# A change to a kernel

A Trainium2 kernel in raw Bass. Each change is traced through the code before it is run; then its result is given, and at the end why.

## The inputs

From the reference program:

~~~python
D_MODEL = 1024
BATCH = 1
SEQ = 512
DEPTH = 2
CTX_LEN = 256
GRID_W = 64
N_MOD = 9
ATTN_WIDTH = 512
CONV_WIDTH = 256
FOURIER_WIDTH = 256
MIX_WIDTH = ATTN_WIDTH + CONV_WIDTH + FOURIER_WIDTH
N_HEADS = 4
HEAD_DIM = 64
V_DIM = 2 * HEAD_DIM
QK_WIDTH = N_HEADS * 2 * HEAD_DIM
V_WIDTH = N_HEADS * V_DIM
ATTN_IN = 2 * QK_WIDTH + V_WIDTH
CONV_IN = 2 * CONV_WIDTH
IN_WIDTH = ATTN_IN + CONV_IN + FOURIER_WIDTH
CONV_K = 31
FOURIER_GROUPS = 4
FOURIER_GDIM = FOURIER_WIDTH // FOURIER_GROUPS
D_FF = 2816
ROPE_BASE = 10000.0
ROT_AXIS = HEAD_DIM // 2
Q_BLOCK = 128
EPS = 1e-6
kernel_name = "hybrid_diffattn_conformer_fnet_macaron_dit"
~~~

The reference program's inputs, by name, type and shape:

~~~text
x: float32 [1, 512, 1024]
c: float32 [1, 1024]
ctx: float32 [1, 256, 1024]
c_ctx: float32 [1024]
w_ada: float32 [2, 1024, 9216]
b_ada: float32 [2, 9216]
g_ffn1: float32 [2, 1024]
g_mix: float32 [2, 1024]
g_ffn2: float32 [2, 1024]
w_ffn1_gate: float32 [2, 1024, 2816]
w_ffn1_up: float32 [2, 1024, 2816]
w_ffn1_down: float32 [2, 2816, 1024]
w_ffn2_gate: float32 [2, 1024, 2816]
w_ffn2_up: float32 [2, 1024, 2816]
w_ffn2_down: float32 [2, 2816, 1024]
w_in: float32 [2, 1024, 2304]
lambda_q1: float32 [2, 64]
lambda_k1: float32 [2, 64]
lambda_q2: float32 [2, 64]
lambda_k2: float32 [2, 64]
g_subln: float32 [2, 128]
w_dw: float32 [2, 31, 256]
b_dw: float32 [2, 256]
g_conv_ln: float32 [2, 256]
b_conv_ln: float32 [2, 256]
w_pw: float32 [2, 256, 256]
b_pw: float32 [2, 256]
w_fourier: float32 [2, 256, 256]
b_fourier: float32 [2, 256]
w_out: float32 [2, 1024, 1024]
g_final: float32 [1024]
~~~

## The kernel

This version passes the check below. Parts that the changes do not touch are left out, as marked.

~~~python
import itertools
import math
from contextlib import ExitStack
import numpy as np
import concourse.bass as bass
from concourse import mybir
DEPTH = 2
D = 1024
LAT, CTX = 512, 256
TOK = LAT + CTX
KD = D // 128
FF = 2816
GW = 256
NG = FF // GW
HEADS = 4
HD = 64
# ... lines 17 to 28 left out
LINE = HALF + LAT + HALF + CTX + HALF
BOTH = ((0, LAT), (LAT, CTX))
ONLY_LAT = ((0, LAT),)
C_LAT = HALF
C_CTX = HALF + LAT + HALF
# ... lines 34 to 62 left out
PIECES = ((0, LAT, 0), (LAT, CTX, 1), (0, LAT // 2, 0), (LAT // 2, LAT // 2, 0))
def seg_order(q):
    return (1, 0) if len(segs_of(q)) == 2 else (3, 2)
def tokens_of(f):
    return sum(n for _, n in segs_of((0, 2, 3, 5)[f]))
# ... lines 68 to 75 left out
    return [(s, j) for s in seg_order(q) for j in range(KD)]
def out_order(l):
    first, second = seg_order(3 * l + 2)
    return [(v, s) for v in range(2) for s in range(len(mix_segs(l)))] + [(2, first), (3, first), (2, second), (3, second)]
def mix_segs(l):
# ... lines 81 to 99 stand in the diff
def attention_steps(l):
    return range(EARLY_UNITS, len(units_of(l)) + O_LAG)
def late_units(l):
    n = len(units_of(l))
    return range(attention_steps(l)[-1] - OT_LAG + 1, n, 2)
def pair_turned(l, i):
    u = i - OT_LAG
    return u - 1 if 0 < u < len(units_of(l)) and u % 2 else None
def units_before(l):
    return sum(len(units_of(x)) for x in range(l))
def segs_before(l):
    return sum(len(mix_segs(x)) for x in range(l))
def last_unit(l, h, s):
    return max(i for i, u in enumerate(units_of(l)) if u[:2] == (h, s))
OUT_ORDER = (2, 3, 0, 1)
class Plan:
    def __init__(self):
        self.n = 0
        self.bank = 0
        self.uses = [0] * 8
        self.slots = {}
        self.tiles = []
        self.raw = {}
        self.split = {}
# ... lines 124 to 133 left out
    def slot(self, key, bank=None):
        if bank is None:
            bank = self.bank
            self.bank = (bank + 1) % 8
        self.slots[key] = (self.n, bank, self.uses[bank])
        self.n += 1
        self.uses[bank] += 1
    def tile(self, key, split=True):
        self.raw[key] = len(self.tiles)
        self.tiles.append(key)
# ... lines 144 to 146 left out
        self.split[key] = self.nsplit
# ... lines 148 to 156 left out
    def occupants(self):
        held = [None] * CHUNKS
        for key, (at, n) in self.place.items():
            last = [held[c % CHUNKS] for c in range(at, at + n)]
            last = [self.lastuse[k] for k in last if k is not None]
            self.prior[key] = max(last, key=lambda slot: self.slots[slot][0]) if last else None
# ... lines 163 to 166 left out
    def ada(self, blocks):
        for kind in ("ada", "adaT"):
            for n, b in enumerate(blocks):
                self.slot((kind, 0, b), (self.bank + n) % 8)
    def first_ada(self):
# ... lines 172 to 180 left out
        for n, key in enumerate((("ada", 0, 1), ("adaT", 0, 1), ("ada", 0, 3), ("adaT", 0, 3))):
            self.slot(key, (self.bank + 4 + n) % 8)
    def halved_tile(self, w, f, g):
        self.tile((w, f, g), split=False)
# ... lines 185 to 190 left out
    def halved(self, w, f, g):
        banks = {}
        for n, p in enumerate(LAST_PRODUCTS if (w, g) == ("U", NG - 1) else PRODUCTS):
            key = (w + "p", f, g, p)
            self.slot(key, banks.get({2: 1, 3: 5, 4: 7}.get(p)))
            banks[p] = self.slots[key][1]
# ... lines 197 to 209 left out
    def side(self, f, n, ahead):
        if n in SIDE_GROUPS[f]:
            self.slot(("side", f, n), (self.bank + ahead) % 8)
# ... lines 213 to 218 left out
        after = (1, 3, 4, 6)[f]
# ... lines 220 to 269 left out
    def score(self, l, i):
        self.slots[("score", l, i)] = (self.n, None, None)
        self.n += 1
    def mix(self, l):
        ms = mix_segs(l)
        ns = len(ms)
        nt = sum(n for _, n in ms) // 128
# ... lines 277 to 295 left out
        for v in range(2):
            self.tile(("V", l, v))
            for t in range(TOK // 128):
                self.slot(("V", l, v, t))
            self.used(("V", l, v), ("V", l, v, TOK // 128 - 1))
        self.tile(("four", l))
        for t in range(nt):
            self.slot(("X", l, t))
# ... lines 304 to 310 stand in the diff
        if l == MIX_SIDE[0] // 2:
            place("side", *MIX_SIDE)
        for s in range(ns):
            place("mean", l, s)
        for j in range(2):
# ... lines 316 to 331 left out
        u = units_of(l)
        self.before_att.append(list(self.uses))
# ... lines 334 to 346 left out
        self.bank = 0
# ... lines 348 to 371 left out
def trunk(nc, a):
    F, R = mybir.dt.float32, mybir.dt.float32r
    ALU, ACT, AX = mybir.AluOpType, mybir.ActivationFunctionType, mybir.AxisListType
    plan = Plan()
    ctx = ExitStack()
    with ctx:
# ... lines 378 to 385 left out
        xT = sb("xT", [128, KD, TOK])
        h_at = used[0]
        h_hi = sb("h_hi", [128, KD, TOK], R)
        h_lo_at = used[0]
        h_lo = sb("h_lo", [128, KD, TOK], R)
# ... lines 391 to 407 left out
        nb = sb("nb", [128, 2, 2])
        sums_at = used[0]
        sums = sb("sums", [128, 2, 2])
        rs = sb("rs", [128, 2, 2])
        warm = sb("warm", [128, 1])
        S3 = 4 * TOK
        E = (used[0] + 31) // 32 * 32
        N = E + 16 * S3
        sqsum = at("sqsum", [128, TOK], F, N)
        std = at("std", [128, TOK], F, N + S3)
        w_sum = at("w_sum", [128, 3, CHUNK], F, N + 2 * S3)
        sq = at("sq", [128, 2, TOK], F, N + 2 * S3)
        def block_buffers(f):
# ... lines 421 to 423 left out
            slots = lambda k, dt, offset: at(f"{k}_{name}", [128, 4, n // 2], dt, offset)
# ... lines 425 to 457 left out
        xnat = at("xnat", [128, TOK // 128, D], F, E)
        part = at("part", [128, 2, 512], F, N + 6 * S3 + 8192)
        kT = at("kT", [128, HEADS, TOK], F, E)
        qT = at("qT", [128, HEADS, TOK], F, E + 4 * S3)
        vN = at("vN", [128, TOK // 128, QKW], F, E + 8 * S3)
        rope_c = at("rope_c", [128, LAT], F, E + 12 * S3)
        rope_s = at("rope_s", [128, LAT], F, E + 12 * S3 + 4 * LAT)
        small_tables = at("small_tables", [128, TILE], F, E + 12 * S3 + 8 * LAT)
        xN = at("xN", [128, TOK // 128, CONVW], F, N)
# ... lines 467 to 469 left out
        e0 = [at(f"e0_{i}", [128, TOK], F, N + offset) for i, offset in enumerate((2 * S3, 3 * S3, 0))]
        zT = at("zT", [128, 2, TOK], F, h_lo_at)
        f_odd = at("f_odd", [128, 2, TOK // 2], F, h_lo_at + 2 * S3)
        fold = [at(f"fold{l}", [128, LAT // 128, LAT], F, w_hi_at + 4 * CHUNK * (plan.place[("fold", l)][0] % CHUNKS))
                for l in range(DEPTH)]
        fT = at("fT", [128, 2, TOK], F, N)
        krope = at("krope", [128, LAT], F, N)
        csq = at("csq", [128, 2, TOK], F, h_at + 4 * S3)
        diag = at("diag", [128, TOK // 128, 128], F, h_at)
        pT = at("pT", [128, 2, TOK // 128, 128], F, h_lo_at)
        e1 = [at(f"e1_{i}", [128, TOK], F, offset) for i, offset in enumerate((E + 12 * S3, N + 8 * S3))]
# ... lines 481 to 493 left out
        a_lo = at("a_lo", [128, HEADS, TOK], R, E + 4 * S3)
        onat = at("onat", [128, LAT // 128, D], F, E)
        rstd_col = at("rstd_col", [128, LAT // 128], F, E + 8 * S3)
        sq_last = at("sq_last", [128, 2, 3, LAT // 2], F, N + 2 * S3)
        std_col = at("std_col", [128, LAT // 128], F, E + 8 * S3 + 32)
        gain_row = at("gain_row", [128, D // 2], F, N + 8 * S3)
        gain_diag = at("gain_diag", [128, KD // 2, 128], F, N + 8 * S3 + 2 * D)
        ps = ctx.enter_context(nc.psum_tensor("ps", [128, 8, 512], F))
        pflat = ps[:].rearrange("p b n -> p (b n)")
        def sem(name):
            return ctx.enter_context(nc.semaphore(name))
        products = sem("products")
# ... lines 506 to 552 left out
        cs_done = sem("cs_done")
        q_ready = sem("q_ready")
        pool_step = sem("pool_step")
        diag_ready = sem("diag_ready")
        osq_done = sem("osq_done")
# ... lines 558 to 563 stand in the diff
        lam_dot = sem("lam_dot")
        lam_exp = sem("lam_exp")
        pad_zeroed = sem("pad_zeroed")
        block = ctx.enter_context(nc.Block())
        rounds = [PAIRS]
# ... lines 569 to 575 left out
        def number(key):
            return plan.slots[key][0] + 1
        def freed(key):
            return plan.slots[key][2] + 1
        def wait_products(eng, key, g=None, it=None):
            eng.wait_ge(products, number(key) if g is None else lin(number, key, g, it))
        def wait_bank(pe, key, g=None, it=None):
            k0 = key if g is None else key(g)
            use = plan.slots[k0][2]
            if use or it is not None:
                pe.wait_ge(bank_free[plan.slots[k0][1]], use if g is None else lin(lambda k: plan.slots[k][2], key, g, it))
        def wait_freed(eng, key, g=None, it=None):
            k0 = key if g is None else key(g)
            eng.wait_ge(bank_free[plan.slots[k0][1]], freed(key) if g is None else lin(freed, key, g, it))
        def bank_of(key):
            return plan.slots[key][1]
        def pt(key, n=512):
            return ps[:, plan.slots[key][1], 0:n]
# ... lines 594 to 603 left out
        def in_ring(w, key):
            at_, n = plan.place[key]
            return w[:, CHUNK * (at_ % CHUNKS):CHUNK * (at_ % CHUNKS + n)]
# ... lines 607 to 637 left out
        def hcount(q, j, s):
            i = seg_order(q).index(s)
# ... lines 640 to 642 left out
        def sqcount(q, s, j):
            return 16 * q + square_order(q).index((s, j)) + 1
        def addcount(q, s, j):
            o = square_order(q)
            last = ADDED if q == 3 * DEPTH else KD
            return 14 * q + sum(1 for x in o[:o.index((s, j)) + 1] if 0 < x[1] < last)
# ... lines 649 to 655 left out
        def side_number(key):
            return side_list.index(key)
# ... lines 658 to 660 left out
        def side_ops(key):
            return KD * sum(streams(k) for k in side_list[:side_number(key)])
# ... lines 663 to 665 left out
        def load_sizes(key):
            dst = raw_of(key)
            k = key[0]
            l = key[1]
            d8 = dst[:].rearrange("p (k n) -> p k n", k=KD)
            if k == "conv":
                c = key[2]
                out = []
                for i, at_ in enumerate((1536 + 128 * c, 1536 + 256 + 128 * c)):
                    out.append((a["w_in"][l, :, at_:at_ + 128].rearrange("(k p) n -> p k n", p=128),
                                d8[:, :, 128 * i:128 * i + 128]))
                return out
            if k == "out":
                at_, src = 256 * key[2], a["w_out"]
            else:
                at_ = {"four": 2048, "V": 1024, "K": 512, "Q": 0}[k] + (256 * key[2] if k != "four" else 0)
                src = a["w_in"]
# ... lines 683 to 707 left out
        def _(sp):
            def load_tokens(t, landed):
                src = a["x"][0, 128 * t:128 * t + 128, :] if t < 4 else a["ctx"][0, 128 * (t - 4):128 * (t - 4) + 128, :]
                sp.dma_start(xnat[:, t, :], src).then_inc(landed, 16)
# ... lines 712 to 714 left out
            for src, dst in ((a["vecc"], vstage[0:3 * KD, 2, :]), (a["sel"], sel[:])):
                sp.dma_start(dst, src).then_inc(cond_landed, 16)
            for t in range(4):
                load_tokens(t, x_landed)
            def load_ada(b, half):
                src = a["w_ada"][0, 512 * half:512 * half + 512, 512 * b:512 * b + 512]
                sp.dma_start(ada_buf[(b, half)][:].rearrange("p (k n) -> p k n", k=4),
                             src.rearrange("(k p) n -> p k n", p=128)).then_inc(ada_landed[(b, half)], 16)
# ... lines 723 to 725 left out
            def load_vectors():
                for src, dst in ((a["vec0"], vstage[0:NROW, 0, :]), (a["vec1"], vstage[0:NROW, 1, :])):
                    sp.dma_start(dst, src).then_inc(const_landed, 16)
                sp.dma_start(tapstage[:], a["vecw"]).then_inc(taps_landed, 16)
            def load_lambdas():
                src = a["lams"].broadcast_to((128, DEPTH * 4 * HD))
                sp.dma_start(lamv[:].rearrange("p l i n -> p (l i n)"), src).then_inc(lam_landed, 16)
# ... lines 733 to 743 left out
            def load(key):
# ... lines 745 to 749 left out
                for i, (src, dst) in enumerate(pairs):
                    sp.dma_start(dst, src).then_inc(raw_landed[plan.raw[key] % RAWS], 16)
# ... lines 752 to 762 left out
            def side(f, n, ks, it=None):
# ... lines 764 to 766 left out
                for k in ks:
# ... lines 768 to 772 left out
                    src = a["w_ada"][l, 128 * k:128 * k + 128, 512 * b:512 * b + 512] if it is None \
                        else a["w_ada"][l, 128 * k:128 * k + 128, col]
                    sp.dma_start(side_raw[k % 2][:], src).then_inc(side_landed[k % 2], 16)
# ... lines 776 to 808 left out
            def load_rope(l):
                wait_products(sp, ("d", 2 * l, NG - 1, KD - 1, last_slots(2 * l)[1]))
                for dst, name in ((rope_c[:], "rope_cos"), (rope_s[:], "rope_sin")):
                    sp.dma_start(dst, a[name]).then_inc(rope_landed, 16)
            def load_small(l):
                if l == 0:
                    sp.dma_start(dft[:], a["dft_groups"]).then_inc(dft_landed, 16)
                for i, src in enumerate((a["w_pw"][l, :, :], a["w_fourier"][l, :, :], a["dft_fold_ctx"])):
                    sp.dma_start(small_tables[:, 512 * i:512 * i + 512].rearrange("p (k n) -> p k n", k=2),
                                 src.rearrange("(k p) n -> p k n", p=128)).then_inc(small_landed, 16)
# ... lines 819 to 934 left out
        VECTORS = ((NROW, vstage[:, 0, :]), (NROW, vstage[:, 1, :]), (128, tapstage[:]), (3 * KD, vstage[:, 2, :]))
        mm = nc.tensor.matmul
# ... lines 937 to 943 left out
        def _(pe):
# ... lines 945 to 948 left out
            def stat(q, s):
# ... lines 950 to 952 left out
                mm(pt(("stat", q, s), n), ones[:], sqsum[:, o:o + n], start=True, stop=True).then_inc(products, 1)
            def stat_column(q, s):
# ... lines 955 to 958 left out
                for t in range(n // 128):
                    out = ps[:, bank_of(("stat", q, s)), t:t + 1]
                    at_ = slice(o + 128 * t, o + 128 * t + 128)
# ... lines 962 to 966 left out
            def ada_block(b):
                key = ("ada", 0, b)
                wait_bank(pe, key)
                for k in range(KD):
# ... lines 971 to 973 left out
                    src = ada_buf[home][:].rearrange("p (k n) -> p k n", k=4)
# ... lines 975 to 1035 left out
            def ffn(f):
# ... lines 1037 to 1041 left out
                def halved(w, g, it=None):
# ... lines 1043 to 1047 left out
                    for n, p in enumerate(LAST_PRODUCTS if (w, g) == ("U", NG - 1) else PRODUCTS):
                        wait_split(lambda x: (w, f, x, p), g, it)
                        if (w, g) == ("G", 2) and p in T_ORDER:
                            pe.wait_ge(t_ready, 4 * f + T_ORDER.index(p) + 1)
# ... lines 1052 to 1172 left out
            def rows(key, slots):
                wait_split(key)
                wh, wl = wk(key, KD)
                for t, slot in slots:
# ... lines 1177 to 1201 left out
            def turn_o(l, u):
                wait_bank(pe, ("OT", l, u))
                pe.wait_ge(o_scaled, units_before(l) + u + 2)
                for v in range(2):
                    last = nc.tensor.transpose(ps[:, bank_of(("OT", l, u)), 128 * v:128 * v + 128], onorm[:, (u + v) % 8, :], ident[:])
                last.then_inc(products, 1)
            def mix(l):
# ... lines 1209 to 1217 left out
                for v in range(2):
                    rows(("V", l, v), [(t, ("V", l, v, t)) for t in range(TOK // 128)])
                rows(("four", l), [(t, ("X", l, t)) for t in range(sum(n for _, n in ms) // 128)])
# ... lines 1221 to 1223 left out
                for v, s in out_order(l):
# ... lines 1225 to 1229 left out
                    for slots in ((outs,) if v == 0 else ((x,) for x in outs)):
                        for slot, _ in slots:
                            wait_bank(pe, slot)
                        for i, k in enumerate(order):
# ... lines 1234 to 1243 left out
                            for slot, col in slots:
# ... lines 1245 to 1248 left out
                        if slots[0][0] == ("out", l, 4, seg_order(q + 1)[1]):
                            stat(q + 1, seg_order(q + 1)[0])
            def fourier(l):
                ms = mix_segs(l)
                ns = len(ms)
                nt = sum(n for _, n in ms) // 128
# ... lines 1255 to 1257 left out
                def conv_mean():
                    pe.wait_ge(acc_ready, 2 * (l + 1))
                    for s, (o, n) in enumerate(ms):
                        ao = 0 if s == 0 else C_CTX - HALF
                        wait_bank(pe, ("mean", l, s))
                        for c in range(2):
                            last = mm(pt(("mean", l, s), n), ones[:], acc[:, c, ao:ao + n], start=(c == 0), stop=(c == 1))
                        last.then_inc(products, 1)
                def conv_var():
                    pe.wait_ge(csq_done, before + 2 * ns)
                    wait_bank(pe, ("var", l))
                    for t in range(nt):
                        for c in range(2):
                            last = mm(ps[:, bank_of(("var", l)), t:t + 1], csq[:, c, 128 * t:128 * t + 128], ones[:, 0:1],
                                      start=(c == 0), stop=(c == 1), skip_group_check=True)
                    last.then_inc(products, 1)
                def conv_spread():
                    pe.wait_ge(diag_ready, sum(n for x in range(l) for _, n in mix_segs(x)) // 128 + nt)
                    for s, (o, n) in enumerate(ms):
                        wait_bank(pe, ("cb", l, s))
                        for i in range(n // 128):
                            last = mm(ps[:, bank_of(("cb", l, s)), 128 * i:128 * i + 128], ones[:], diag[:, o // 128 + i, :],
                                      start=True, stop=True, skip_group_check=True)
                        last.then_inc(products, 1)
                def point_wise():
                    for p in range(2):
                        for s, (o, n) in enumerate(ms):
                            ao = 0 if s == 0 else C_CTX - HALF
                            wait_bank(pe, ("pw", l, p, s))
                            pe.wait_ge(cs_done, before + 2 * s + 2)
                            for c in range(2):
# ... lines 1289 to 1295 stand in the diff
                    side_product(MIX_SIDE[0], lambda x: x, MIX_SIDE[1])
                conv_mean()
                pe.wait_ge(dft_landed, 16)
                pe.wait_ge(small_landed, 48 * (l + 1))
                pe.wait_ge(fold_landed, 16 * (l + 1))
                wait_freed(pe, ("X", l, nt - 1))
                wait_freed(pe, ("X", l, nt - 2))
                for j in range(2):
                    for s, (o, n) in enumerate(ms):
# ... lines 1305 to 1307 left out
                        for k in range(nk):
                            table = fold[l][:, k, :] if s == 0 else small[:, 2, k, :]
                            last = mm(pt(key, n), xN[:, o // 128 + k, 128 * j:128 * j + 128], table,
# ... lines 1311 to 1315 left out
                for j in range(2):
                    for s, (o, n) in enumerate(ms):
# ... lines 1318 to 1320 left out
                        for i, x in enumerate((slice(0, m), slice(m, n))):
                            last = mm(ps[:, bank_of(key), x], dft[:, i, :], zT[:, j, o + x.start:o + x.stop],
# ... lines 1323 to 1326 left out
                for p in range(2):
                    for s, (o, n) in enumerate(ms):
                        key = ("Fo", l, p, s)
                        wait_bank(pe, key)
                        for j in range(2):
                            wait_freed(pe, ("F", l, j, s))
                            last = mm(pt(key, n), small[:, 1, j, 128 * p:128 * p + 128], fT[:, j, o:o + n],
                                      start=(j == 0), stop=(j == 1))
                        last.then_inc(products, 1)
# ... lines 1336 to 1342 stand in the diff
                    wait_freed(pe, ("K", l, h, 1))
                if need:
# ... lines 1345 to 1362 stand in the diff
                        turn_o(l, pair_turned(l, i))
                    if i < len(us):
                        score(l, i)
                    def turn_p(half):
# ... lines 1367 to 1369 left out
                        if half == 0:
                            pe.wait_ge(p_ready, u_before + u + 1)
                        for n, k in enumerate(range(3 * half, 3 * half + 3) if us[u][1] == 0 else range(2)):
                            last = nc.tensor.transpose(ps[:, 6, 128 * n:128 * n + 128], e0[u % 3][:, 128 * k:128 * k + 128], ident[:])
# ... lines 1374 to 1376 left out
                    if 0 <= i - O_LAG < len(us):
# ... lines 1378 to 1382 left out
                        for k in ks:
                            last = mm(ps[:, 7, 0:128], pT[:, u % 2, k if s == 0 else k - 4, :],
# ... lines 1385 to 1388 left out
                pe.wait_ge(exp_done, 2 * (u_before + len(us)))
            def turn_vector(i):
                wait_bank(pe, ("vec", i))
                n, src = VECTORS[i]
                nc.tensor.transpose(ps[:, bank_of(("vec", i)), 0:n], src[0:n], ident[0:n, 0:n]).then_inc(products, 1)
            pe.wait_ge(ident_landed, 16)
            for s in (1, 0):
                o, n = BOTH[s]
                pe.wait_ge(ctx_landed if s else x_landed, 16 * (n // 128))
                for j in range(KD):
                    key = ("xin", s, j)
                    wait_bank(pe, key)
                    for t in range(n // 128):
                        last = nc.tensor.transpose(ps[:, bank_of(key), 128 * t:128 * t + 128],
# ... lines 1403 to 1414 left out
            for i, t in enumerate(OUT_ORDER):
                if i == 1:
                    stat_column(3 * DEPTH, seg_order(3 * DEPTH)[1])
                for half in range(2):
                    key = ("xout", t, half)
                    wait_bank(pe, key)
                    for k in range(HK):
                        j = HK * half + k
                        wait_freed(pe, ("d", 2 * DEPTH - 1, NG - 1, j, seg_order(3 * DEPTH)[i // 2]))
                        out, x = ps[:, bank_of(key), 128 * k:128 * k + 128], xT[:, j, 128 * t:128 * t + 128]
                        if half == 0:
                            last = nc.tensor.transpose(out, x, ident[:])
                        else:
                            last = mm(out, x, gain_diag[:, k, :], start=True, stop=True, skip_group_check=True)
# ... lines 1429 to 1437 left out
        def _(act):
            steps = [0]
            def split(key, g=None, it=None):
                k0 = key if g is None else key(g)
                wait_landed(act, key, g, it)
                if plan.prior[k0] is not None:
                    prior = lambda k: number(plan.prior[k])
                    act.wait_ge(products, prior(k0) if g is None else lin(prior, key, g, it))
                act_fn(in_ring(w_hi, k0), raw_of(k0)[:], ACT.Copy).then_inc(w_hi_done, 1)
# ... lines 1447 to 1491 left out
            def ffn(f, nxt):
# ... lines 1493 to 1495 left out
                def taken(w, p, dst, g, it=None):
                    key = lambda x: (w + "p", f, x, p)
                    wait_products(act, key, g, it)
                    act_fn(dst, pt(key(g), n_half), ACT.Copy).then_inc(bank_free[bank_of(key(g))], 1)
# ... lines 1500 to 1517 left out
                def hid_high(g, it=None):
# ... lines 1519 to 1522 left out
                    for c in range(2):
# ... lines 1524 to 1529 left out
                        src = sil if g == 1 else pair_prod[g % 2]
                        act_fn(pair_hi[g % 2][:, 2 * c:2 * c + 2, :], src[:, 2 * c:2 * c + 2, :], ACT.Copy).then_inc(hid_hi_done, 1)
# ... lines 1532 to 1559 left out
                def parts(w, ps_, g, it=None):
                    for p in ps_:
                        split_part(w, f, p, g, it)
                def pair(x, it=None):
# ... lines 1564 to 1573 left out
                    else:
                        parts("D", (0, 1), x - 1, it)
                        gate_taken(5, x, it)
                        parts("D", (2, 3), x - 1, it)
                    gate_corner(x, it)
                    parts("U", (1, 6), x, it)
                    gate_rest(x, it)
                    parts("U", (5, 7, 2, 3, 4), x, it)
                    if last:
                        parts("D", range(4), x)
# ... lines 1584 to 1594 left out
                    parts("G", (1, 6, 5, 7, 2), y, it)
                    up_taken(1, x, it)
                    parts("G", (3, 4), y, it)
                    up_taken(5, x, it)
                    parts("U", (1, 6, 5, 7), y, it)
                    hid_high(x, it)
                    gate_taken(1, y, it)
                    parts("U", (2, 3), y, it)
                    gate_taken(5, y, it)
                    parts("U", (4,), y, it)
                    parts("G", (1,), z, it)
                    gate_corner(y, it)
                    parts("G", (6, 5), z, it)
                    gate_rest(y, it)
                    parts("G", (7,), z, it)
                    up_taken(1, y, it)
                    parts("G", (2, 3), z, it)
                    up_taken(5, y, it)
                    parts("G", (4,), z, it)
                    parts("D", (0, 1, 2), x, it)
# ... lines 1615 to 1617 left out
                parts("G", (1, 6, 5, 7), 2)
                std_silu(1, 1)
                hid_high(1)
                parts("G", (2, 3, 4), 2)
                parts("D", (0, 1, 2), 0)
# ... lines 1623 to 1650 left out
            def mix(l):
                ms = mix_segs(l)
                ns = len(ms)
                def copy(key, dst, n, scale=1.0):
                    wait_products(act, key)
                    act_fn(dst, pt(key, n), ACT.Copy, scale=scale).then_inc(bank_free[bank_of(key)], 1)
                nt = sum(n for _, n in ms) // 128
# ... lines 1658 to 1663 left out
                def queries(h):
                    for s, (o, n) in enumerate(ms):
                        copy(("Q", l, h, s), qT[:, h, o:o + n], n, HD ** -0.5)
                split(("conv", l, 0))
                for h in range(HEADS):
                    copy(("K", l, h, 1), kT[:, h, LAT:TOK], CTX)
                for h in (0, 1):
                    copy(("K", l, h, 0), kT[:, h, 0:LAT], LAT)
                split(("conv", l, 1))
                for h in (2, 3):
                    copy(("K", l, h, 0), kT[:, h, 0:LAT], LAT)
# ... lines 1675 to 1683 left out
                    queries(h)
                split(("four", l))
                for v in range(2):
                    for t in range(TOK // 128):
# ... lines 1688 to 1694 stand in the diff
                    k0, n = 3 * half, 3 if us[u][1] == 0 else 2
                    act_fn(pT[:, u % 2, k0:k0 + n, :], ps[:, 6, 0:128 * n].rearrange("p (k n) -> p k n", k=n),
# ... lines 1697 to 1711 stand in the diff
                    wait_freed(act, ("O", l, u))
                    if u_before + u >= 2:
                        act.wait_ge(osq_done, u_before + u - 1)
                    act_fn(ojunk[:, u % 2, :], onorm[:, u % 8, :], ACT.Square, accum_out=osq[:, u % 8:u % 8 + 1]).then_inc(osq_done, 1)
# ... lines 1716 to 1721 left out
                for t in range(nt):
                    copy(("X", l, t), xN[:, t, :], 256)
                for st in range(2):
                    exponent(0, st)
# ... lines 1726 to 1737 left out
                for st in range(2):
                    exponent(1, st)
                copy_z(1)
                for j in range(2):
                    for s, (o, n) in enumerate(ms):
                        key, m = ("F", l, j, s), n // 2
                        wait_products(act, key)
                        act_fn(f_odd[:, j, o // 2:o // 2 + m - 1], ps[:, bank_of(key), m + 1:n], ACT.Copy).then_inc(odd_copied, 1)
# ... lines 1746 to 1766 left out
                for i in range(EARLY_UNITS, len(us) + OT_LAG):
# ... lines 1768 to 1772 left out
                        copy_p(i - T_LAG, 0)
                    if i < len(us):
                        exponent(i, 0)
                    if 0 <= i - T_LAG < len(us) and us[i - T_LAG][1] == 0:
# ... lines 1777 to 1784 stand in the diff
                root_table()
                for j in range(4):
                    square(q, second, j)
                    square(q, first, j)
# ... lines 1789 to 1802 left out
            def take_vector(i, dst):
                wait_products(act, ("vec", i))
                act_fn(dst, ps[:, bank_of(("vec", i)), 0:VECTORS[i][0]], ACT.Copy).then_inc(bank_free[bank_of(("vec", i))], 1)
# ... lines 1806 to 1847 left out
        dve_ = nc.vector
        tt, stt = dve_.tensor_tensor, dve_.scalar_tensor_tensor
        @block.vector
        def _(dve):
# ... lines 1852 to 1859 left out
            def split(key, g=None, it=None):
                k0 = key if g is None else key(g)
                dve.wait_ge(w_hi_done, high_number(key) if g is None else lin(high_number, key, g, it))
                tt(in_ring(w_lo, k0), raw_of(k0)[:], in_ring(w_hi, k0).bitcast(F), ALU.subtract).then_inc(w_split, 1)
            def over_rms(q, s):
                o, n = PIECES[s][:2]
                wait_freed(dve, ("stat", q, s))
                step(dve_.reciprocal(rstd[:, o:o + n], std[:, o:o + n]))
# ... lines 1868 to 1884 left out
            def ada(blocks):
                for b in blocks:
                    key = ("adaT", 0, b)
                    wait_products(dve, key)
                    dve_.tensor_copy(mod[:, 0, 4 * b:4 * b + 4, :],
                                     ps[:, bank_of(key), 0:8].rearrange("p (j v) -> p j v", v=2)).then_inc(bank_free[bank_of(key)], 1)
# ... lines 1891 to 1938 left out
            def side_column(f, n, it=None):
# ... lines 1940 to 1948 left out
                at_ = 4 * b if it is None else it * 8 + 4 * b
                dve_.tensor_copy(mod[:, l, bass.ds(at_, 4), 0:vs],
                                 side_col[:, 0:4 * vs, 0].rearrange("p (v j) -> p j v", v=vs)).then_inc(side_done, 1)
            def ffn(f, nxt):
# ... lines 1953 to 2003 left out
                def bank_add(w, p, out, src, g, it=None):
                    key = lambda x: (w + "p", f, x, p)
                    dst = block_of(w, g)
                    wait_products(dve, key, g, it)
                    tt(dst[:, out, :], pt(key(g), n_half), dst[:, src, :], ALU.add).then_inc(bank_free[bank_of(key(g))], 1)
# ... lines 2009 to 2011 left out
                def corner(w, g, it=None):
# ... lines 2013 to 2016 left out
                    dst = block_of(w, g)
                    tt(dst[:, 3, :], dst[:, 3, :], dst[:, 1, :], ALU.add).then_inc(corner_done, 1)
# ... lines 2019 to 2062 left out
                def hid_low(g, it=None):
                    for c in range(2):
                        dve.wait_ge(hid_hi_done, lin(lambda x: hid_number(f, x, c), lambda x: x, g, it))
                        x = slice(2 * c, 2 * c + 2)
                        src = sil if g == 1 else pair_prod[g % 2]
                        tt(pair_lo[g % 2][:, x, :], src[:, x, :], pair_hi[g % 2][:, x, :].bitcast(F), ALU.subtract)\
                            .then_inc(hid_ready, 1)
                def half_add(x, js, it=None):
                    for j in js:
                        halves = ((0, n_half, 0),), ((n_half, LAT - n_half, 0), (LAT, CTX, 1))
                        for half, pieces in enumerate(halves if down_parts(f) == 2 else (((0, LAT, 0),),)):
                            key = lambda y: ("d", f, y, j, half)
                            wait_products(dve, key, x, it)
                            for o, n, v in pieces:
                                at_ = o - n_half * half
# ... lines 2078 to 2247 left out
            def inverse_rms(s):
                t, nt = PIECES[s][0] // 128, PIECES[s][1] // 128
                wait_freed(dve, ("stat", 3 * DEPTH, s))
                dve_.reciprocal(rstd_col[:, t:t + nt], std_col[:, t:t + nt]).then_inc(rstd_ready, 1)
# ... lines 2252 to 2262 left out
            def mix(l):
                ms = mix_segs(l)
                ns = len(ms)
                n_line = LAT if ns == 1 else LAT + HALF + CTX
# ... lines 2267 to 2271 left out
                for c in range(2):
                    for at0 in (0, C_LAT + LAT, C_CTX + CTX)[:ns + 1]:
                        step(dve_.memset(yline[:, c, at0:at0 + HALF], 0.0))
                def rotate(x, h, done, before):
                    step(dve_.stream_shuffle(krope[:], x[:, h, 0:LAT], SWAP))
                    settle()
                    step(tt(krope[:], krope[:], rope_s[:], ALU.mult))
                    step(tt(x[:, h, 0:LAT], x[:, h, 0:LAT], rope_c[:], ALU.mult))
                    settle()
                    tt(x[:, h, 0:LAT], x[:, h, 0:LAT], krope[:], ALU.add).then_inc(done, 1)
                def rotate_k(h):
# ... lines 2283 to 2285 left out
                    rotate(kT, h, k_ready, HEADS * l + h)
                def rotate_q(h):
# ... lines 2288 to 2293 left out
                    rotate(qT, h, q_ready, HEADS * l + h)
# ... lines 2295 to 2304 left out
                def tap(c, i):
                    w = wdw[:, 62 * l + 2 * i + c:62 * l + 2 * i + c + 1]
                    src = yline[:, c, i:i + n_line]
                    if i == 0:
# ... lines 2309 to 2311 left out
                        last_tap[c] = step(dve_.tensor_scalar(acc[:, c, 0:n_line], src, w, vcol[:, l, b0 + c:b0 + c + 1],
# ... lines 2313 to 2315 left out
                    ins = stt(out=acc[:, c, 0:n_line], in0=src, scalar=w, in1=acc[:, c, 0:n_line], op0=ALU.mult, op1=ALU.add)
# ... lines 2317 to 2354 left out
                us = units_of(l)
                u_before = units_before(l)
# ... lines 2357 to 2360 left out
                    col = ROW[name][0] + p
                    dve.wait_ge(mix_hi_done, before + p * ns + s + 1)
                    stt(out=h_lo[:, chunk0 + p, o:o + n], in0=pt(key, n), scalar=vcol[:, l, col:col + 1],
                        in1=h_hi[:, chunk0 + p, o:o + n].bitcast(F), op0=ALU.add, op1=ALU.subtract)\
                        .then_inc(bank_free[bank_of(key)], 1)
# ... lines 2366 to 2379 stand in the diff
                    c, n = ratio[:, i % 8:i % 8 + 1], TOK if s == 0 else CTX
                    step(dve_.reciprocal(rs[:, i % 2, 1:2], esum[:, i % 16, 1:2]))
                    settle()
                    step(dve_.tensor_scalar(c, rs[:, i % 2, 1:2], esum[:, i % 16, 0:1], neglam[:, l:l + 1], ALU.mult, ALU.mult))
# ... lines 2384 to 2386 left out
                def unfold(j):
                    for s, (o, n) in enumerate(ms):
                        key, m = ("F", l, j, s), n // 2
                        dve.wait_ge(odd_copied, 2 * segs_before(l) + ns * j + s + 1)
                        bank = ps[:, bank_of(key), :]
                        even, odd = bank[:, 1:m], f_odd[:, j, o // 2:o // 2 + m - 1]
                        out = fT[:, j, o:o + n]
                        dve_.tensor_copy(out[:, 0:n:m], bank[:, 0:m + 1:m])
# ... lines 2395 to 2434 left out
                def take_o(u):
                    wait_products(dve, ("O", l, u))
                    dve_.tensor_copy(onorm[:, u % 8, :], ps[:, 7, 0:128]).then_inc(bank_free[7], 1)
                def head_low(u):
                    h, s, t = us[u]
                    o = ms[s][0] + 128 * t
                    dve.wait_ge(head_hi_done, (u_before + u) // 2 + 1)
# ... lines 2442 to 2444 left out
                for i in range(EARLY_UNITS, len(us) + OT_LAG):
                    if pair_turned(l, i) is not None:
                        head_low(pair_turned(l, i))
                    if i < len(us):
                        maximum(i)
                    if 1 <= i <= len(us):
# ... lines 2451 to 2458 stand in the diff
                    wait_products(dve, key)
                    stt(out=xT[:, j, o:o + n], in0=pt(key, n), scalar=gate[:, l, 1, j, v:v + 1], in1=xT[:, j, o:o + n],
                        op0=ALU.mult, op1=ALU.add).then_inc(bank_free[bank_of(key)], 1)
                q = 3 * l + 2
# ... lines 2463 to 2481 left out
            dve_.memset(cpad[:], 0.0).then_inc(pad_zeroed, 1)
            def take_tokens(s):
                o, n = BOTH[s]
                for j in range(KD):
                    key = ("xin", s, j)
                    wait_products(dve, key)
                    dve_.tensor_copy(xT[:, j, o:o + n], pt(key, n)).then_inc(bank_free[bank_of(key)], 1)
            def lambda_dots():
                dve.wait_ge(lam_landed, 16)
                for l in range(DEPTH):
                    for i in range(2):
# ... lines 2493 to 2495 left out
                        ins = dve_.reduce_sum(lamw[:, 2 * l + i:2 * l + i + 1], lamp[:], AX.X)
# ... lines 2497 to 2500 left out
            def lambdas():
                dve.wait_ge(lam_exp, 1)
                for l in range(DEPTH):
                    step(tt(neglam[:, l:l + 1], lamw[:, 2 * l + 1:2 * l + 2], lamw[:, 2 * l:2 * l + 1], ALU.subtract))
                    settle()
                    step(dve_.tensor_scalar(neglam[:, l:l + 1], neglam[:, l:l + 1], -LAM_INIT[l], None, ALU.add))
                    wait_freed(dve, ("vec", l))
                    g0 = ROW["g_subln"][0]
                    step(dve_.tensor_scalar(gsub[:, l:l + 1], vcol[:, l, g0:g0 + 1], 1.0 - LAM_INIT[l], None, ALU.mult))
# ... lines 2510 to 2540 left out
def shape_tables():
# ... lines 2542 to 2549 left out
    both = np.zeros((128, 2, 128), np.float32)
    for g in range(2):
        both[64 * g:64 * g + 64, 0, 64 * g:64 * g + 64] = cd
        both[64 * g:64 * g + 64, 1, 64 * g:64 * g + 64] = -sd
    rot = HD // 2
    inv = (10000.0 ** (-np.arange(0, rot, 2, dtype=np.float32) / np.float32(rot))).astype(np.float32)
    t = np.arange(LAT)
    pos = np.stack([t // GRID_W, t % GRID_W]).astype(np.float32)
    rc, rsn = np.zeros((128, LAT), np.float32), np.zeros((128, LAT), np.float32)
# ... lines 2559 to 2566 left out
    return {"dft_fold": folded(LAT), "dft_fold_ctx": folded(CTX), "dft_groups": both,
# ... lines 2568 to 2589 left out
~~~

## The check

Each version is built for the chip and then run in the instruction-level simulator with its race detector on. The run must end, and the outputs must be finite and agree with the reference within bounds. A version can fail by a data race, a semaphore race, a deadlock, NaN or inf, wrong values, a read of memory that it has not written, or a refusal by the build. The simulator fills memory that was never written with NaN and refuses most reads of bytes that still belong to an earlier tile.

## Change 1, to the kernel above

~~~diff
--- before.py
+++ after.py
@@ -81,19 +81,15 @@
     return BOTH if l < DEPTH - 1 else ONLY_LAT
 def units_of(l):
     return [(h, s, t) for h in range(HEADS) for s in range(len(mix_segs(l))) for t in range(mix_segs(l)[s][1] // 128)]
-def score_slots(l):
-    out, n, busy_until = [], 0, [0, 0, 0]
-    for i, (h, s, t) in enumerate(units_of(l)):
-        mine = [(n + k) % 3 for k in range(2 if s == 0 else 1)]
-        if i != EARLY_UNITS - 2:
-            n += len(mine)
-        out.append((mine, max(busy_until[x] for x in mine)))
-        for k, x in enumerate(mine):
-            busy_until[x] = 2 * i + (k + 1 if s == 0 else 2)
+def score_sets(l):
+    out, last = [], {}
+    for i in range(len(units_of(l))):
+        mine = 0 if i < EARLY_UNITS else (i + 1) % 2
+        out.append((mine, 2 * last[mine] + 2 if mine in last else 0))
+        last[mine] = i
     return out
-def maxima_before(l, i):
-    return sum(2 if s == 0 else 1 for x in range(l) for h, s, t in units_of(x)) \
-        + sum(2 if s == 0 else 1 for h, s, t in units_of(l)[:i])
+def latents_before(l, i):
+    return sum(s == 0 for x in range(l) for h, s, t in units_of(x)) + sum(s == 0 for h, s, t in units_of(l)[:i])
 T_LAG, O_LAG, OT_LAG = 2, 3, 9
 EARLY_UNITS = 2
 BATCH = 4
@@ -304,7 +300,7 @@
         self.used(("four", l), ("X", l, nt - 1))
         self.hold(("fold", l), TILE // CHUNK)
         self.before_scores.append(list(self.uses))
-        banks = itertools.cycle(range(4, 8))
+        banks = itertools.cycle(range(3, 8))
         def place(*key):
             self.slot(key, next(banks))
         self.score(l, 0)
@@ -558,6 +554,7 @@
         o_scaled = sem("o_scaled")
         head_hi_done = sem("head_hi_done")
         max_done = sem("max_done")
+        early_keys = sem("early_keys")
         exp_done = sem("exp_done")
         p_ready = sem("p_ready")
         mix_hi_done = sem("mix_hi_done")
@@ -1289,7 +1286,7 @@
                                 last = mm(pt(("pw", l, p, s), n), small[:, 0, c, 128 * p:128 * p + 128], acc[:, c, ao:ao + n],
                                           start=(c == 0), stop=(c == 1))
                             last.then_inc(products, 1)
-                for b in range(4):
+                for b in range(3):
                     pe.wait_ge(bank_free[b], plan.before_scores[l][b])
                 score(l, 0)
                 if l == MIX_SIDE[0] // 2:
@@ -1336,7 +1333,7 @@
                 point_wise()
             def score(l, i):
                 h, s, t = units_of(l)[i]
-                mine, need = score_slots(l)[i]
+                mine, need = score_sets(l)[i]
                 if t == 0 and s == 0:
                     pe.wait_ge(q_ready, HEADS * l + h + 1)
                     pe.wait_ge(k_ready, HEADS * l + h + 1)
@@ -1345,18 +1342,22 @@
                     pe.wait_ge(exp_done, 2 * units_before(l) + need)
                 o = mix_segs(l)[s][0] + 128 * t
                 if s == 0:
-                    parts = [(st, 2 * mine[st] + half, 384 * half, 384) for half in range(2) for st in range(2)]
+                    parts = [(0, 0, 0, 0, 512), (1, 1, 256, 0, 256), (1, 2, 0, 256, 512), (0, 1, 0, 512, 256)]
                 else:
-                    parts = [(st, 2 * mine[0] + st, LAT, CTX) for st in range(2)]
-                for st, b, ko, n in parts:
+                    parts = [(st, st, 0, LAT, CTX) for st in range(2)]
+                for st, b, at_, ko, n in parts:
                     r = slice(64 * st, 64 * st + 64)
-                    last = mm(ps[:, b, 0:n], qT[r, h, o:o + 128], kT[r, h, ko:ko + n],
+                    if s == 0 and (st, b) == (0, 1):
+                        pe.wait_ge(early_keys, latents_before(l, i) + 1)
+                    last = mm(ps[:, 3 * mine + b, at_:at_ + n], qT[r, h, o:o + 128], kT[r, h, ko:ko + n],
                               start=True, stop=True, skip_group_check=True)
+                    if s == 0 and (st, b) == (1, 1):
+                        last.then_inc(early_keys, 1)
                 last.then_inc(products, 1)
             def attention(l):
                 us = units_of(l)
                 u_before = units_before(l)
-                for b in (4, 5):
+                for b in (3, 4, 5):
                     pe.wait_ge(bank_free[b], plan.before_att[l][b])
                 for i in attention_steps(l):
                     if pair_turned(l, i) is not None:
@@ -1688,7 +1689,7 @@
                         copy(("V", l, v, t), vN[:, t, 256 * v:256 * v + 256], 256)
                 us = units_of(l)
                 u_before = units_before(l)
-                slots = score_slots(l)
+                sets = score_sets(l)
                 def copy_p(u, half):
                     key = ("T", l, u, half)
                     wait_products(act, key)
@@ -1697,15 +1698,15 @@
                            ACT.Copy).then_inc(bank_free[6], 1)
                 def exponent(i, st):
                     h, s, t = us[i]
-                    mine = slots[i][0]
-                    act.wait_ge(max_done, maxima_before(l, i) + (st + 1 if s == 0 else 1))
+                    bank = 3 * sets[i][0]
+                    act.wait_ge(max_done, u_before + i + 1)
                     dst = e0[i % 3][:] if st == 0 else e1[i % 2][:]
                     if s == 0:
-                        dst = dst.rearrange("p (b n) -> p b n", b=2)
-                        src = ps[:, 2 * mine[st]:2 * mine[st] + 2, 0:384]
+                        at_ = 512 * bank + TOK * st
+                        src = pflat[:, at_:at_ + TOK]
                     else:
                         dst = dst[:, 0:CTX]
-                        src = ps[:, 2 * mine[0] + st, 0:CTX]
+                        src = ps[:, bank + st, 0:CTX]
                     act_fn(dst, src, ACT.Exp, bias=nb[:, i % 2, st:st + 1], scale=1.0,
                            accum_out=esum[:, i % 16, st:st + 1]).then_inc(exp_done, 1)
                 def square_o(u):
@@ -1777,8 +1778,9 @@
                         copy_p(i - T_LAG, 1)
                     if i < len(us):
                         exponent(i, 1)
-                    if i in (4, 7, 10):
-                        split(("out", l, (4, 7, 10).index(i)))
+                    if i in (4, 7):
+                        split(("out", l, (4, 7).index(i)))
+                split(("out", l, 2))
                 split(("out", l, 3))
                 q = 3 * l + 2
                 first, second = seg_order(q)
@@ -2366,14 +2368,12 @@
                 def maximum(i):
                     h, s, t = us[i]
                     wait_products(dve, ("score", l, i))
-                    p, mine = i % 2, score_slots(l)[i][0]
+                    p, bank = i % 2, 3 * score_sets(l)[i][0]
                     if s == 0:
-                        for st in range(2):
-                            dve_.reduce_max(nb[:, p, st:st + 1], ps[:, 2 * mine[st]:2 * mine[st] + 2, 0:384], AX.XY,
-                                            negate=True).then_inc(max_done, 1)
+                        both = pflat[:, 512 * bank:512 * bank + 2 * TOK].rearrange("p (s n) -> p s n", s=2)
                     else:
-                        dve_.reduce_max(nb[:, p, :], ps[:, 2 * mine[0]:2 * mine[0] + 2, 0:CTX], AX.X,
-                                        negate=True).then_inc(max_done, 1)
+                        both = ps[:, bank:bank + 2, 0:CTX]
+                    dve_.reduce_max(nb[:, p, :], both, AX.X, negate=True).then_inc(max_done, 1)
                 def combine(i):
                     h, s, t = us[i]
                     dve.wait_ge(exp_done, 2 * (u_before + i + 1))
@@ -2451,8 +2451,9 @@
                         combine(i - 1)
                     if 0 <= i - O_LAG < len(us):
                         take_o(i - O_LAG)
-                    if i in (5, 8, 11):
-                        split(("out", l, (5, 8, 11).index(i)))
+                    if i in (5, 8):
+                        split(("out", l, (5, 8).index(i)))
+                split(("out", l, 2))
                 def add_out(j, s):
                     o, n, v = PIECES[s]
                     key = ("out", l, j, s)
~~~

### Trace

1. The hunks, in order.
   - `score_slots` becomes `score_sets`: two sets of three PSUM banks instead of three of two pairs. `maxima_before` becomes `latents_before`.
   - The plan's `place` cycle goes from banks 4..7 to 3..7.
   - A semaphore `early_keys` is added.
   - The PE wait before `score(l, 0)` covers banks 0..2 instead of 0..3.
   - `score` writes a packed layout over three banks, with an inc and a wait on `early_keys`.
   - `attention` waits for banks 3, 4, 5 instead of 4, 5.
   - `exponent` waits `u_before + i + 1` on `max_done` and reads `pflat`.
   - On ACT and DVE, `split(("out", l, 2))` moves behind the loop.
   - `maximum` is one `reduce_max` with one increment per unit.

2. Set numbers by hand. Units 0 and 1 get set 0, unit 2 gets set 1, unit 3 set 0, unit 4 set 1. Needs: unit 0 is 0; unit 1 is 2*0+2 = 2; unit 2 is 0; unit 3 is 2*1+2 = 4; unit 4 is 2*2+2 = 6; unit 23 (layer 0's last) is 2*21+2 = 44. ACT adds two to `exp_done` per unit, so need 4 means units 0 and 1 are exponentiated. Each reuse of a set therefore waits for both exponents of its previous holder, and those follow that holder's maximum through `max_done`.

3. First holders. Unit 0 writes banks 0..2 after `for b in range(3)` on `before_scores`. Unit 2 writes banks 3..5 with no `exp_done` wait, but `for b in (3, 4, 5)` waits for `before_att`. That snapshot of `uses` is taken after the placed keys, so bank 3's new tenants are counted. Is bank 3 used by both sides in the early phase? Early units stay in set 0 (banks 0..2) and placed keys in 3..7, so the two are disjoint.

4. The layout, with TOK = 768. Stream 0 has keys 0..511 in bank 0 columns 0..511 and keys 512..767 in bank 1 columns 0..255: flat 0..767. Stream 1 has keys 0..255 in bank 1 columns 256..511 and keys 256..767 in bank 2: flat 768..1535. `at_ = 512 * bank + TOK * st` reads exactly these, in key order, into a [128, 768] destination. For set 1 the range is 1536..3071, which ends with bank 5. Each matmul stays in one bank with at most 512 columns. Context units write 256 columns in banks 0 and 1 of the set and read `ps[:, bank + st, 0:CTX]`. These agree.

5. Does bank 1 suffer from two row tiles? Stream 0 uses rows 0..63 and stream 1 rows 64..127, and the Trainium skill's PSUM page says TensorE writes from different row tiles of one tiling mode into one bank x quadrant collide. The order is (0,0), (1,1), (1,2), (0,1). The (1,1) matmul carries `then_inc(early_keys, 1)`, and (0,1) is preceded by `pe.wait_ge(early_keys, latents_before(l, i) + 1)`. First latent unit: waits 1, and one increment has been issued. Unit 4 in layer 0 (h=0, s=1) skips both. Unit 6 has 4 latent units before it and waits 5, the fifth increment. Layer 1 starts at 16 and waits 17. The increment is attached to the matmul itself, so it marks completion. Collision closed.

6. The second `start=True` into bank 1 clears the written-bits there. Does it lose stream 1's half? The same skill page says only bits are cleared, not data, and nothing accumulates afterwards. Both halves survive.

7. `last` is (0,1), 256 columns, while (1,2) has 512 columns on the other row tile. Could `products` rise before (1,2) ends? The TensorE page of the Trainium skill states that matmuls start and end in program order and that one increment on the last is sound. Closed by that rule.

8. `maximum`: input [128, 2, 768] from one PSUM tensor, reduced over X into `nb[:, p, :]` of [128, 2]. Shapes agree, with one PSUM input and an SBUF output. The context input [128, 2, 256] is the same as before. `max_done` reaches `u_before + i + 1` after unit i, for both kinds of unit. `exponent(i, 0)` now waits for both streams' maxima, which is stronger than before. ACT and DVE on one bank: `exponent(i)` starts after `maximum(i)`, and `maximum(i+1)` reads the other set, or for unit 1 waits for a score that itself waits for `exp_done` 2.

9. Buffer reuse. `nb[:, i % 2]` is rewritten by `maximum(i)`, which stands behind `combine(i-2)` on DVE, and that waits for `exp_done` of unit i-2. `e1[i % 2]` is rewritten by ACT after `max_done` i+1, which on DVE stands behind `combine(i-2)`. `e0[i % 3]` is rewritten by `exponent(i, 0)` after `copy_p(i-2, 0)`, whose product follows the turns of unit i-3.

10. Can the coarser sets deadlock? At PE step 5, `score` 5 needs `exp_done` 8, unit 3's exponents at ACT step 3. Those need `maximum(3)` (score 3 issued) and `copy_p(1)` (PE step 3's turn). That turn needs `p_ready` of unit 1, from `combine(1)` at DVE step 2. All lie earlier in PE order. The last unit follows the same pattern with a lag of two, so no cycle forms.

11. The five-bank cycle. A placed key now waits for the key five back; before, the preceding key on PE already waited for that one. The blocking is no stronger. Does a weaker bank wait expose SBUF? `fT` overlies `xN` at N, but `unfold` follows F products, issued behind every read of `xN`. `e0[2]`, also at N, is written for unit 2 only, whose score follows the `Fo` products. `pT` overlies `zT`, but it is written after turns that follow the F products. Nothing printed relied on the four-bank distance.

12. After attention, PE waits `exp_done` for all units before the out products use banks 0..5, as before.

13. `split(("out", l, 2))` moved on both engines. ACT order is 0, 1, 2, 3 still; DVE runs 2 after its loop and before `add_out`. ACT's loop does not need this split, and DVE's version waits only for ACT's high part. PE consumes out tile 2 after tiles 0 and 1, after attention. Split 3's DVE line is left out, as are the SP loads' raw waits. No printed wait inside attention depends on tile 2.

14. Old names `score_slots` and `maxima_before` are replaced at every printed use. One semaphore is added; the total cannot be formed from the printed lines.

15. The riskiest access is the write of (0,1) into bank 1 beside (1,1), closed by the wait on `early_keys`. The other delicate place, bank 3's double role, is closed by the `before_att` wait on banks 3, 4, 5. No fault was found, so the forecast is that it passes.

Verdict before the run: it passes the check (chance of passing: 87 in 100).

### Result

The version passed the check. It also gave the right result on a Trainium2 chip.

## Why change 1 passed

A near version failed with a data race:

~~~text
PsumBankConflict: PSUM bank conflict (core 0): PE WRITE(ps) and the earlier PE WRITE(ps) both use PSUM bank 1, partitions 0-31, and nothing orders them: the earlier instruction is PE instruction #4130 and engine PE is only synchronized with PE instructions through #4056. PSUM collision: two Tensor Engine matmuls from different row tiles (stationary operands at SBUF partitions 64 and 0, tiling mode 64x128) write the same PSUM bank quadrant (partitions 0-127 and 0-127) without ordering. The PE array runs different row tiles of one tiling mode concurrently; on trn2 this is NRT error 1004 (PSUM_COLLISION) at 4 or more fp32 columns per matmul and silently wrong sums at 1-2 columns.
[cut]
~~~

From that version to this one:

~~~diff
--- before.py
+++ after.py
@@ -89,4 +89,6 @@
         last[mine] = i
     return out
+def latents_before(l, i):
+    return sum(s == 0 for x in range(l) for h, s, t in units_of(x)) + sum(s == 0 for h, s, t in units_of(l)[:i])
 T_LAG, O_LAG, OT_LAG = 2, 3, 9
 EARLY_UNITS = 2
@@ -553,4 +555,5 @@
         head_hi_done = sem("head_hi_done")
         max_done = sem("max_done")
+        early_keys = sem("early_keys")
         exp_done = sem("exp_done")
         p_ready = sem("p_ready")
@@ -1345,6 +1348,10 @@
                 for st, b, at_, ko, n in parts:
                     r = slice(64 * st, 64 * st + 64)
+                    if s == 0 and (st, b) == (0, 1):
+                        pe.wait_ge(early_keys, latents_before(l, i) + 1)
                     last = mm(ps[:, 3 * mine + b, at_:at_ + n], qT[r, h, o:o + 128], kT[r, h, ko:ko + n],
                               start=True, stop=True, skip_group_check=True)
+                    if s == 0 and (st, b) == (1, 1):
+                        last.then_inc(early_keys, 1)
                 last.then_inc(products, 1)
             def attention(l):
~~~

The new layout packs 768 keys per stream into three banks, so the set's middle bank is shared: `(1, 1, 256, 0, 256)` puts stream 1's first 256 keys in columns 256..511 and `(0, 1, 0, 512, 256)` puts stream 0's last 256 in columns 0..255. The streams contract over `slice(64 * st, 64 * st + 64)`, so the two writers are different row tiles. In the passing kernel before the change, `2 * mine[st] + half` gave each stream its own banks.

The PSUM page states the rule, and the message repeats it: different row tiles of one tiling mode may not write one bank quadrant unordered; here they did so at disjoint columns. Queue order alone is not enough.

What orders the pair is `last.then_inc(early_keys, 1)` on the (1, 1) matmul and `pe.wait_ge(early_keys, latents_before(l, i) + 1)` before (0, 1). The count is exact: one increment per latent unit, one wait for the next value.

The near version lacks just these lines, the helper and the semaphore's declaration. Its message names two PE writes to bank 1, stationary operands at partitions 64 and 0, synchronized only through #4056 while the earlier write is #4130. That fits (1, 1) followed by (0, 1) in set 0; bank 1 and the partitions match, though the message quotes no source line.

The trace in hindsight. The forecast was right. Step 5 decided it: it found the two row tiles in bank 1 and closed them with the increment and wait on `early_keys`, with counts 1, 5 and 17 that recount correctly.
Step 11 is false in "is written for unit 2 only": `e0[i % 3]` gives that buffer to units 5, 8 and so on as well; unit 2 is its first writer, so the conclusion stands. Step 1's "three of two pairs" is a slip: the old code had three pairs of banks, of which a latent unit took two.
Step 13 rested partly on left-out lines, the DVE split 3 and the loads, and step 14 could not total the semaphores; step 9's reading of `combine` and the `e0` reuse also used partly hidden code. The result settles these doubts for this build and run.

To carry over. When a change packs matmul outputs from different row tiles of one tiling mode into one PSUM bank quadrant, check that a wait that implies the first matmul's completion, or an explicit drain, stands before the second, since disjoint columns and PE queue order do not keep them apart.
